# Gated convolution mixer and product-key expert layer with norms

A Trainium2 kernel in raw Bass, and a series of changes to it. Each change is traced through the code, then its result is given.

The sync queue streams weight units through a four-slot ring `raw`. The scalar engine makes `w_hi` and GPSIMD makes `w_lo`, or the vector engine does in the value phase; the tensor engine then sums three products per chunk in PSUM, and the scalar engine takes most results out. The vector engine runs the taps of conv_b, the dot products over rows that GPSIMD gathers by indirect DMA, and the weighted sums of value rows. The last 128 tokens take the gathered path, while the other 416 run densely over all experts. Counting semaphores, raised by each producer and waited on with `wait_ge`, order the engines, the rings and the PSUM banks.

## The inputs

The reference program's inputs, by name, type and shape:

~~~text
x_prompt: float32 [1, 512, 1024]
x_sample: float32 [1, 32, 1024]
cache_conv_a: float32 [1, 1, 2, 512]
cache_conv_b: float32 [1, 1, 30, 512]
norm_mix_g: float32 [1, 1024]
w_in: float32 [1, 1024, 2560]
conv_a_w: float32 [1, 3, 512]
conv_b_w: float32 [1, 31, 512]
conv_b_b: float32 [1, 512]
conv_norm_g: float32 [1, 512]
conv_norm_b: float32 [1, 512]
out_norm_a_g: float32 [1, 512]
out_norm_b_g: float32 [1, 512]
w_out: float32 [1, 1024, 1024]
norm_ffn_g: float32 [1, 1024]
w_q: float32 [1, 1024, 2048]
sub_keys: float32 [1, 8, 2, 128, 128]
u_experts: float32 [1, 16384, 1024]
v_experts: float32 [1, 16384, 1024]
final_norm_g: float32 [1024]
~~~

## The kernel

This version passes the check below. Parts that the changes do not touch are left out, as marked.

~~~python
from contextlib import ExitStack
import concourse.bass as bass
from concourse import mybir
F32 = mybir.dt.float32
F32R = mybir.dt.float32r
U32 = mybir.dt.uint32
I32 = mybir.dt.int32
F16 = mybir.dt.float16
ALU = mybir.AluOpType
ACT = mybir.ActivationFunctionType
AX_X = mybir.AxisListType.X
P = 128
D = 1024
KC = D // P
T_PROMPT, T_SAMPLE = 512, 32
T = T_PROMPT + T_SAMPLE
HALF = T // 2
WIDTH = 512
WC = WIDTH // P
TAPS_A, TAPS_B = 3, 31
HIST_A, HIST_B = TAPS_A - 1, TAPS_B - 1
PAD_A = 2 * HIST_A + T
PAD_B = 2 * HIST_B + T
HEADS, TOPK, NKEYS = 8, 16, 128
TILES = (T + P - 1) // P
EPS = 1e-6
POOL_Y = 3
Y_PIECES = ((POOL_Y, 5), (0, 2), (5, 7), (2, POOL_Y), (7, KC))
POOL_SQ = 3
SQ_X = KC - POOL_SQ
SQ_H = SQ_X + 3 * WC
SQ_Y = SQ_H + KC + 2
XQ = 4
RING = 4
N_IN, N_OUT, N_Q = 5 * WC, KC, 2 * HEADS
N_U = NKEYS
N_V = NKEYS
GROUP = 8
GROUPS = N_V // GROUP
QUARTER = 4
OUTPUTS = 2 * KC
FIRST_OUT = N_IN
FIRST_Q = FIRST_OUT + N_OUT
FIRST_U = FIRST_Q + N_Q
FIRST_V = FIRST_U + N_U
N_UNITS = FIRST_V + N_V
GATE_UP = 2.0 ** 14
GATHERED = 128
DENSE = T - GATHERED
DHALF = DENSE // 2
TILE_AT = tuple(t * P for t in range(TILES - 1)) + (DENSE,)
DTILES = TILES - 1
GT = 32
GTS = DENSE // GT
BATCH = 4
BATCHES = GT // BATCH
U_BEFORE = 14
U_AFTER = N_U // RING - U_BEFORE - GTS
LOW_LAP = FIRST_V // RING
SLOTS = HEADS * TOPK
ROWS_RING = 8
EARLY_HEADS = 1
DOTS_A_HEAD = 5
DOTS_A_GROUP = 6
DOTS_EARLY = (HEADS - EARLY_HEADS) * DOTS_A_HEAD
DOTS_BEFORE = DOTS_EARLY + GTS * DOTS_A_GROUP
FIRST_SUM, LAST_SUM = 3, N_V - 8
AHEAD = 3
def sums_until(v):
    return SLOTS * (min(max(v + 1, FIRST_SUM), LAST_SUM) - FIRST_SUM) // (LAST_SUM - FIRST_SUM)
def fetched_by(u):
    n = u - FIRST_U - 8
    if n < -2:
        return 0
    heads = DOTS_A_HEAD * max(7 * n // (RING * U_BEFORE - 6), 0)
    groups = DOTS_A_GROUP * max(u - FIRST_U - RING * U_BEFORE - 2, 0) // RING
    return min(min(heads, DOTS_EARLY) + groups, SLOTS) + ROWS_RING
PARAMS = {}
N_PARAMS = 0
for _name, _n in (("mix_g", KC), ("ffn_g", KC), ("final_g", KC), ("conv_a_w", WC * TAPS_A),
                  ("conv_b_w", WC * TAPS_B), ("conv_b_b", WC), ("conv_norm_g", WC), ("conv_norm_b", WC),
                  ("out_a_g", WC), ("out_b_g", WC), ("hist_a", WC * HIST_A), ("hist_b", WC * HIST_B)):
    PARAMS[_name] = N_PARAMS
    N_PARAMS += _n
CACHE_A = WC * 2 * HIST_A
N_CACHE = CACHE_A + WC * 2 * HIST_B
def build(nc, stream, x_t, params, sub_keys, u_rows, v_rows, final_g, y_t, y_rows, caches):
    gates_dram = nc.dram_tensor("gates_dram", (GTS, P, NKEYS, GT), F32, kind="Internal").ap()
    acts_dram = nc.dram_tensor("acts_dram", (N_U, P, DENSE), F32, kind="Internal").ap()
    with ExitStack() as ctx:
        def sb_in(stack, name, shape, dt=F32):
            return stack.enter_context(nc.sbuf_tensor(name, shape, dt))
        def sb(name, shape, dt=F32):
            return sb_in(ctx, name, shape, dt)
        def sem(name):
            return ctx.enter_context(nc.semaphore(name))
# ... lines 97 to 171 left out
        ps_unit = ctx.enter_context(nc.psum_tensor("ps_unit", [P, 4, 512], F32))
        ps_misc = ctx.enter_context(nc.psum_tensor("ps_misc", [P, 4, 512], F32))
# ... lines 174 to 181 left out
        act_took = sem("act_took")
        dve_took = sem("dve_took")
        consts_made = sem("consts_made")
        iota_made = sem("iota_made")
        ident_made = sem("ident_made")
        sq_made = sem("sq_made")
        x_sq_made = sem("x_sq_made")
        out_half_done = sem("out_half_done")
        late_out_done = sem("late_out_done")
        hid_made = sem("hid_made")
        sum_done = sem("sum_done")
        std_made = sem("std_made")
        sq_added = sem("sq_added")
# ... lines 195 to 253 left out
        def par_col(name, i, n=1):
            return par[:, PARAMS[name] + i:PARAMS[name] + i + n]
        def halves(ap):
            return ap.rearrange("p (a b) -> p a b", a=2)
        def half(ap, a):
            return ap[:, a * HALF:(a + 1) * HALF]
        def dhalf(ap, a):
            return ap[:, a * DHALF:(a + 1) * DHALF]
        def dense_psum(j):
            return ps_unit[:, j % 2, 0:DENSE]
# ... lines 264 to 267 left out
        def by_slot(n, a, b):
            bank = ps_misc[:, 2 + n // 2].bitcast(F16)
            return bank[:, 512 * (n % 2) + a:512 * (n % 2) + b]
        def value_psum(k):
            return (ps_unit, ps_misc)[k // 4][:, k % 4, 0:DENSE]
        def wait_split(engine, lap, j, by_dve):
            if by_dve:
                engine.wait_ge(low_made, RING * (lap - LOW_LAP) + j + 1)
            else:
                engine.wait_ge(hi_made, RING * lap + j + 1)
                engine.wait_ge(lo_made, RING * lap + j + 1)
        def unit_psum(j):
            return ps_unit[:, 2 * (j % 2):2 * (j % 2) + 2, 0:HALF]
        def sum_psum(pair_of_banks):
            return ps_misc[:, 2 * pair_of_banks:2 * pair_of_banks + 2, 0:HALF]
        def tap_product(c, k):
            at = (k + TAPS_A * (c % 2)) * PAD_A
            return nrm[:].rearrange("p k t -> p (k t)")[:, at:at + HIST_A + T]
        tap_sums = [ps_misc[:, 2 * n:2 * n + 2, :].rearrange("p b n -> p (b n)")[:, 0:HIST_B + T] for n in range(2)]
        def out_psum(q):
            return sum_psum(q - 2) if q in (2, 3) else unit_psum(q)
        @block.sync
        def _(sp):
            def load(lap, j, by_dve=False):
                if not (isinstance(lap, int) and lap == 0):
                    wait_split(sp, lap - 1, j, by_dve)
                src = stream[bass.ds(RING * lap + j, 1)].rearrange("a p n -> p (a n)")
                sp.dma_start(raw[:, j, :], src).then_inc(raw_in[j], 16)
            def load_acts(quarter, s):
                for n in range(RING):
                    sp.wait_ge(act_saved[n], 16 * (quarter + 1))
                acts = acts_dram[bass.ds(QUARTER * quarter, QUARTER)].rearrange("e p t -> p e t")
                sp.dma_start(acts_in[:, s], acts).then_inc(acts_back[s], 16)
            def load_gates(group, s):
                g = gates_dram[:, :, bass.ds(GROUP * group, GROUP), :].rearrange("g p e t -> p g (e t)")
                sp.dma_start(gates_in[:, s].rearrange("p g e t -> p g (e t)"), g).then_inc(gates_back[s], 16)
            sp.dma_start(par[:], params).then_inc(params_in, 16)
            load(0, 0)
            for q in range(XQ):
                part = slice(q * KC // XQ, (q + 1) * KC // XQ)
                sp.dma_start(hid[:, part], x_t[:, part]).then_inc(x_in[q], 16)
            for j in range(1, RING):
                load(0, j)
            first_load = FIRST_V // RING - U_AFTER + 2
            with sp.Fori(1, first_load) as lap:
                for j in range(RING):
                    load(lap, j)
            sp.wait_ge(g_saved[0], 16 * ((GTS + 1) // 2))
            sp.wait_ge(g_saved[1], 16 * (GTS // 2))
            for s in range(2):
                load_gates(s, s)
                for j in range(RING):
                    load(first_load + s, j)
                load_acts(s, s)
            sp.wait_ge(act_took, N_IN + N_Q)
            sp.dma_start(gain_rows, final_g.rearrange("p (k n) -> p k n", k=KC)).then_inc(gain_in, 16)
            for lap in range(first_load + 2, FIRST_V // RING + 2):
                for j in range(RING):
                    load(lap, j, lap > LOW_LAP)
            def value_group(pair_lap, s, gates_too=True):
                group = 2 * pair_lap + s
                for q in range(2):
                    sp.wait_ge(prod_made, GROUP * group + QUARTER * (q + 1))
                    load_acts(2 * group + q + 2, q)
                    if q and gates_too:
                        load_gates(group + 2, s)
                    for j in range(RING):
                        load(FIRST_V // RING + 2 * group + q + 2, j, True)
# ... lines 336 to 342 left out
            sp.wait_ge(y_saved, 16 * 2 * len(Y_PIECES))
            sp.wait_ge(cache_saved, 16)
        @block.gpsimd
        def _(pool):
# ... lines 347 to 349 left out
            nc.gpsimd.memset(ident[:], 0.0).then_inc(ident_made, 1)
            pool.wait_ge(ident_made, 1)
            nc.gpsimd.affine_select(out=ident[:], in_=ident[:], compare_op=ALU.not_equal, fill=1.0, base=0,
                                    pattern=[[-1, P]], channel_multiplier=1).then_inc(ident_made, 1)
            def split_low(lap, j):
                pool.wait_ge(raw_in[j], 16 * (lap + 1))
                pool.wait_ge(hi_made, RING * lap + j + 1)
                if not (isinstance(lap, int) and lap == 0):
                    pool.wait_ge(unit_done, RING * (lap - 1) + j + 1)
                nc.gpsimd.tensor_tensor(w_lo[:, j, :], raw[:, j, :], w_hi[:, j, :].bitcast(F32),
                                        ALU.subtract).then_inc(lo_made, 1)
            steps = [0]
            def step(ins):
                ins.then_inc(pool_step, 1)
                steps[0] += 1
                pool.wait_ge(pool_step, steps[0])
            def times(out, a, b):
                return nc.gpsimd.tensor_tensor(out, a, b, ALU.mult)
            def plus(out, a, b):
                return nc.gpsimd.tensor_tensor(out, a, b, ALU.add)
            rstd_2 = std[:]
            split_low(0, 0)
            for k in range(KC - POOL_SQ, KC):
                pool.wait_ge(x_in[k * XQ // KC], 16)
                times(sq[:, k], hid[:, k], hid[:, k]).then_inc(x_sq_made, 1)
            split_low(0, 1)
            for u in range(N_IN):
                if u == 0:
                    split_low(0, 2)
                    split_low(0, 3)
                    pool.wait_ge(rstd_made, 1)
                elif 1 < u < N_IN - 1:
                    split_low((u + 2) // RING, (u + 2) % RING)
                if u == 2:
                    step(times(rstd_2, rstd[:], rstd[:]))
                c, part = (u - 2 * WC) // 3, (u - 2 * WC) % 3
                pool.wait_ge(act_took, u + 1)
                if u == 0:
                    continue
                if u < 2 * WC:
                    times(proj[:, u], proj[:, u], rstd[:]).then_inc(in_scaled, 1)
                    continue
                h, cc, b = (proj[:, 2 * WC + 3 * c + n] for n in range(3))
                if part == 1:
                    step(times(h, h, rstd_2))
                    pool.wait_ge(pads_ready, 1)
                    times(pad_a[:, c, HIST_A:HIST_A + T_PROMPT], h[:, 0:T_PROMPT], cc[:, 0:T_PROMPT])
                    times(pad_a[:, c, 2 * HIST_A + T_PROMPT:PAD_A], h[:, T_PROMPT:T],
                          cc[:, T_PROMPT:T]).then_inc(pad_a_made, 1)
                if part == 2:
                    times(b, b, rstd[:]).then_inc(pool_step, 1)
                    pool.wait_ge(taps_made, c + 1)
                    taps = [tap_product(c, k) for k in range(TAPS_A)]
                    plus(taps[0], taps[0], taps[1]).then_inc(pool_step, 1)
# ... lines 404 to 428 left out
            def fetch(n):
                table, s = (u_rows, v_rows)[n // SLOTS], n % SLOTS
                if n >= ROWS_RING:
                    pool.wait_ge(row_used, n - ROWS_RING + 1)
                nc.gpsimd.indirect_dma_start(
                    out=rows[:, n % ROWS_RING, :], out_offset=None, in_=table,
                    in_offset=bass.IndirectOffsetOnAxis(ap=expert[:, s:s + 1], axis=0),
                ).then_inc(row_in[n % ROWS_RING], 16)
# ... lines 437 to 453 left out
        def _(pe):
            def unit(lap, j, hi, lo, chunk_ready=None):
                u = RING * lap + j
                pe.wait_ge(hi_made, u + 1)
                pe.wait_ge(lo_made, u + 1)
                out = unit_psum(j)
                for k in range(KC):
                    if chunk_ready:
                        chunk_ready(k)
                    for n, (w, m) in enumerate(((w_hi, hi), (w_hi, lo), (w_lo, hi))):
                        for a in range(2):
                            last = nc.tensor.matmul(out[:, a, :], w[:, j, k * P:(k + 1) * P],
                                                    m[:, k, a * HALF:(a + 1) * HALF],
                                                    start=(k == 0 and n == 0), stop=(k == KC - 1 and n == 2))
                last.then_inc(unit_done, 1)
            def channel_sum(src, ks, chunks, to, n_sq=None):
                for k in ks:
                    if n_sq is not None:
                        pe.wait_ge(sq_made, n_sq + k + 1)
                    for a in range(2):
                        last = nc.tensor.matmul(sum_psum(to)[:, a, :], ones[:], src(k)[:, a * HALF:(a + 1) * HALF],
                                                start=(k == 0), stop=(k == chunks - 1))
                    if k == chunks - 1:
                        last.then_inc(sum_done, 1)
            def total(squares, n, last_made, to, halves_of=(0, 1)):
                for src, last_one in ((squares[:, 0], False), (squares[:, KC - 1], True)):
                    if last_one:
                        pe.wait_ge(*last_made)
                    else:
                        pe.wait_ge(sq_added, n)
                    for a in halves_of:
                        last = nc.tensor.matmul(sum_psum(to)[:, a, :], ones[:], half(src, a),
                                                start=not last_one, stop=last_one)
                last.then_inc(sum_done, 1)
            def x_ready(k):
                pe.wait_ge(mov_hi_made, k + 1)
                pe.wait_ge(mov_lo_made, k + 1)
            def squares_ready(k):
                for at, n, made, src in ((2, POOL_SQ, x_sq_made, sq[:, KC - 1]), (KC - 3, 1, sq_added, sq[:, 0])):
                    if k == at:
                        pe.wait_ge(made, n)
                        for a in range(2):
                            last = nc.tensor.matmul(sum_psum(0)[:, a, :], ones[:], half(src, a),
                                                    start=(k == 2), stop=(k != 2))
                        if k != 2:
                            last.then_inc(sum_done, 1)
            pe.wait_ge(consts_made, 2)
            for j in range(RING):
                if j >= 2:
                    pe.wait_ge(act_took, j - 1)
                unit(0, j, mov_hi, mov_lo, (x_ready, squares_ready, None, None)[j])
            with pe.Fori(1, N_IN // RING) as lap:
                for j in range(RING):
                    pe.wait_ge(act_took, RING * lap + j - 1)
                    unit(lap, j, mov_hi, mov_lo)
            def out_unit(group, n):
                j = n % RING
                ready = KC + group * WC if n == 0 else None
                u = FIRST_OUT + group * WC + n
                pe.wait_ge(hi_made, u + 1)
                pe.wait_ge(lo_made, u + 1)
                for o in range(2):
                    q = KC * group + 2 * n + o
                    if q in (2, 3):
                        pe.wait_ge(std_made, 5 - q)
                    elif q > 3:
                        pe.wait_ge(dve_took, q - 3 if q < 6 else q - 1)
                    out = out_psum(q)
                    for k in range(WC):
                        if ready and o == 0:
                            pe.wait_ge(mov_hi_made, ready + k + 1)
                            pe.wait_ge(mov_lo_made, ready + k + 1)
                        for m, (w, mov) in enumerate(((w_hi, mov_hi), (w_hi, mov_lo), (w_lo, mov_hi))):
                            for a in range(2):
                                at = (WC * o + k) * P
                                last = nc.tensor.matmul(out[:, a, :], w[:, j, at:at + P],
                                                        mov[:, WC * group + k, a * HALF:(a + 1) * HALF],
                                                        start=(k == 0 and m == 0), stop=(k == WC - 1 and m == 2))
                    last.then_inc(unit_done if o else out_half_done, 1)
            pe.wait_ge(conv_b_made, WC)
            channel_sum(lambda c: proj[:, 2 * c], range(WC), WC, 0)
            channel_sum(lambda c: sq[:, c], range(WC), WC, 1, SQ_X + WC - 1)
            pe.wait_ge(a_added, 1)
            pe.wait_ge(sq_made, SQ_X + 2 * WC)
            channel_sum(lambda n: sq[:, (WC, KC - 1)[n]], range(2), 2, 0)
            pe.wait_ge(act_took, N_IN)
            out_unit(0, 0)
# ... lines 541 to 546 left out
            for n in range(WC - 1):
                out_unit(1, n)
            pe.wait_ge(hi_made, FIRST_Q)
            pe.wait_ge(lo_made, FIRST_Q)
            for a in range(2):
                for o in range(2):
                    if a == 0:
                        pe.wait_ge(dve_took, OUTPUTS - 3 + o)
                    for k in range(WC):
                        for m, (w, mov) in enumerate(((w_hi, mov_hi), (w_hi, mov_lo), (w_lo, mov_hi))):
                            at = (WC * o + k) * P
                            last = nc.tensor.matmul(unit_psum(o)[:, a, :], w[:, RING - 1, at:at + P],
                                                    half(mov[:, WC + k], a),
                                                    start=(k == 0 and m == 0), stop=(k == WC - 1 and m == 2))
                    last.then_inc(unit_done if a and o else late_out_done, 1)
            total(sq, 2, (sq_made, SQ_H + KC), 0, (0,))
            total(sq, 3, (sq_made, SQ_H + KC + 2), 0, (1,))
# ... lines 564 to 593 left out
            def key_view(head, s, side):
                return keys[:, bass.ds(2 * head + side, 1), :].rearrange("p a n -> p (a n)")
# ... lines 596 to 618 left out
            def u_unit(lap, j):
                pe.wait_ge(act_took, N_IN + N_Q + RING * lap + j - 1)
                wait_split(pe, FIRST_U // RING + lap, j, False)
                for k in range(KC):
                    for n, (w, m) in enumerate(((w_hi, mov_hi), (w_hi, mov_lo), (w_lo, mov_hi))):
                        last = nc.tensor.matmul(dense_psum(j), w[:, j, k * P:(k + 1) * P], m[:, k, 0:DENSE],
                                                start=(k == 0 and n == 0), stop=(k == KC - 1 and n == 2))
                last.then_inc(unit_done, 1)
# ... lines 627 to 633 left out
            def turn(n):
                for t in range(DTILES):
                    src = (ij, gate_parts)[n // 2][:, n % 2, t].rearrange("p h k -> p (h k)")
                    last = nc.tensor.transpose(by_slot(n, t * P, (t + 1) * P), src, ident_half[:])
                last.then_inc(turned, 1)
# ... lines 639 to 654 left out
            def gate_group(tg):
                for j in range(RING):
                    gate_batch(tg, 2 * j)
                    gate_batch(tg, 2 * j + 1)
                    u_unit(tg + U_BEFORE, j)
# ... lines 660 to 665 left out
            def value_ready(lap, j):
                wait_split(pe, FIRST_V // RING + lap, j, True)
                pe.wait_ge(prod_lo_made, RING * lap + j + 1)
            def value_chunk(k, j, out, part, first=False, last=False):
                for n, (w, m) in enumerate(((w_hi, prod_hi), (w_hi, prod_lo), (w_lo, prod_hi))):
                    ins = nc.tensor.matmul(out, w[:, j, k * P:(k + 1) * P], m[:, j, part],
                                           start=(first and n == 0), stop=(last and n == 2))
                return ins
            def value_unit(lap, j, first=False, closing=None):
                value_ready(lap, j)
                for k in range(KC):
                    last = value_chunk(k, j, value_psum(k), slice(0, DENSE), first, last=(k == closing))
                last.then_inc(unit_done, 1)
# ... lines 679 to 694 left out
            def last_total(a):
                for k, made, n in ((0, sq_added, 4), (KC - 1, sq_made, SQ_Y + KC + a)):
                    pe.wait_ge(made, n)
                    last = nc.tensor.matmul(ps_unit[:, 2 + a, 0:DHALF], ones[:], dhalf(sq_f[:, k], a),
                                            start=(k == 0), stop=(k == KC - 1))
                last.then_inc(sum_done, 1)
# ... lines 701 to 710 left out
        def _(act):
            def split_high(lap, j):
                lap, j = lap + j // RING, j % RING
                act.wait_ge(raw_in[j], 16 * (lap + 1))
                if not (isinstance(lap, int) and lap == 0):
                    act.wait_ge(unit_done, RING * (lap - 1) + j + 1)
                nc.scalar.activation(w_hi[:, j, :], raw[:, j, :], ACT.Copy).then_inc(hi_made, 1)
            def take(lap, j, out, func=ACT.Copy):
                act.wait_ge(unit_done, RING * lap + j + 1)
                nc.scalar.activation(halves(out), unit_psum(j % RING), func).then_inc(act_took, 1)
            def root(n, to, scale):
                act.wait_ge(sum_done, n)
                nc.scalar.activation(halves(std[:]), sum_psum(to), ACT.Sqrt, bias=eps[:], scale=scale).then_inc(std_made, 1)
            split_high(0, 0)
            act.wait_ge(params_in, 16)
            for k in range(KC):
                act.wait_ge(x_in[k * XQ // KC], 16)
                nc.scalar.activation(mov_hi[:, k], hid[:, k], ACT.Copy,
                                     scale=par_col("mix_g", k)).then_inc(mov_hi_made, 1)
            split_high(0, 1)
            for k in range(KC - POOL_SQ):
                nc.scalar.activation(sq[:, k], hid[:, k], ACT.Square).then_inc(sq_made, 1)
            split_high(0, 2)
            split_high(0, 3)
            take(0, 0, proj[:, 0])
            root(1, 0, 1.0 / D)
            def gates_of(c):
                act.wait_ge(in_scaled, 2 * c + 1)
                nc.scalar.activation(proj[:, 2 * c + 1], proj[:, 2 * c + 1], ACT.Sigmoid).then_inc(sigmoid_made, 1)
            def taps_of(c):
                act.wait_ge(pad_a_made, c + 1)
                for k in range(TAPS_A):
                    last = nc.scalar.activation(tap_product(c, k), pad_a[:, c, k:k + HIST_A + T], ACT.Copy,
                                                scale=par_col("conv_a_w", c * TAPS_A + k))
                last.then_inc(taps_made, 1)
            def squares_a(c):
                act.wait_ge(ya_made, c + 1)
                nc.scalar.activation(sq[:, WC + c], proj[:, 2 * WC + 3 * c], ACT.Square).then_inc(sq_made, 1)
            def group_high(c, src, gain):
                nc.scalar.activation(mov_hi[:, c], src, ACT.Copy, scale=gain).then_inc(mov_hi_made, 1)
            for u in range(N_IN):
                c, part = (u - 2 * WC) // 3, (u - 2 * WC) % 3
# ... lines 753 to 826 left out
            def q_unit(lap, j, split=True):
                if split:
                    split_high(FIRST_Q // RING + lap, j + 2)
                take(FIRST_Q // RING + lap, j, q_ring[:, j])
# ... lines 831 to 849 left out
            def spill(lap, j):
                act.wait_ge(act_took, N_IN + N_Q + RING * lap + j + 1)
                dst = acts_dram[bass.ds(RING * lap + j, 1)].rearrange("a p t -> p (a t)")
                act.dma_start(dst, act_ring[:, j % 2]).then_inc(act_saved[j], 16)
            def u_unit(lap, j, first=False, between=None):
                split_high(FIRST_U // RING + lap, j + 2)
                if not first:
                    act.wait_ge(act_saved[(j + 2) % RING], 16 * (lap + j // 2))
                if between:
                    between()
                act.wait_ge(unit_done, FIRST_U + RING * lap + j + 1)
                nc.scalar.activation(act_ring[:, j % 2], dense_psum(j), ACT.Gelu).then_inc(act_took, 1)
                spill(lap, j)
# ... lines 863 to 870 left out
            def exponents(n, t0, t1):
                act.wait_ge(shifted, n + 1)
                nc.scalar.activation(gate[:, t0 * HEADS:t1 * HEADS], gate[:, t0 * HEADS:t1 * HEADS],
                                     ACT.Exp).then_inc(exp_made, 1)
# ... lines 875 to 882 left out
            def take_gates(tg, s, b):
                act.wait_ge(g_done, BATCHES * tg + b + 1)
                nc.scalar.activation(gates[:, s, :, BATCH * b:BATCH * (b + 1)].rearrange("p i t -> p t i"),
                                     ps_misc[:, b % 2, :].rearrange("p (t i) -> p t i", t=BATCH),
                                     ACT.Copy, scale=1.0 / GATE_UP).then_inc(g_took, 1)
            def gate_group(tg):
                s = tg % 2
                for j in range(RING):
                    def between():
                        if j == 0 and tg > 1:
                            act.wait_ge(g_saved[s], 16 * (tg // 2))
                        take_gates(tg, s, 2 * j)
                        take_gates(tg, s, 2 * j + 1)
# ... lines 896 to 899 left out
                gate_group(tg)
            def product_high(v):
                act.wait_ge(prod_made, v + 1)
                if v >= RING:
                    act.wait_ge(unit_done, FIRST_V + v - RING + 1)
                nc.scalar.activation(prod_hi[:, v % RING], prod[:, v % 2], ACT.Copy).then_inc(prod_hi_made, 1)
            for lap in range(N_U // RING - U_AFTER, N_U // RING):
                for j in range(RING):
                    u_unit(lap, j)
                    if lap == N_U // RING - 1 and j < AHEAD:
                        product_high(j)
            act.wait_ge(unit_done, FIRST_V)
            for v in range(N_V):
                if v < N_V - 2:
                    split_high(FIRST_V // RING, v + 2)
                if v < N_V - AHEAD:
                    product_high(v + AHEAD)
                if v == 0:
                    act.wait_ge(row_used, SLOTS)
                    nc.scalar.activation(gelu[:], dots[:], ACT.Gelu).then_inc(gelu_made, 1)
                if v == LAST_SUM + 2:
                    act.wait_ge(row_sum_made, 1)
                    nc.scalar.activation(row_std[:], row_sum[:], ACT.Sqrt, bias=eps[:],
                                         scale=1.0 / D).then_inc(row_std_made, 1)
            for k in range(KC - 1):
                act.wait_ge(dve_took, OUTPUTS + k + 1)
                nc.scalar.activation(sq_f[:, k], hid[:, k, 0:DENSE], ACT.Square).then_inc(sq_made, 1)
                if k < POOL_Y:
                    nc.scalar.activation(y_sb[:, k], hid[:, k, 0:DENSE], ACT.Copy,
                                         scale=par_col("final_g", k)).then_inc(y_gained, 1)
            for a in range(2):
                act.wait_ge(late_took, a + 1)
                nc.scalar.activation(dhalf(sq_f[:, KC - 1], a), dhalf(hid[:, KC - 1], a), ACT.Square).then_inc(sq_made, 1)
                act.wait_ge(sum_done, 8 + a)
                nc.scalar.activation(dhalf(std[:], a), ps_unit[:, 2 + a, 0:DHALF], ACT.Sqrt, bias=eps[:],
# ... lines 935 to 944 left out
        def _(dve):
            count = {"n": 0, "loop": 0}
            def step(ins):
                ins.then_inc(dve_step, 1)
                count["n"] += 1
            def settle():
                dve.wait_ge(dve_step, count["n"] + count["loop"])
            def settle_for_max():
                settle()
                dve.sem_inc(dve_step, 1)
                count["n"] += 1
            def mov_low(n0, k, src, gain):
                dve.wait_ge(mov_hi_made, n0 + 1)
                nc.vector.scalar_tensor_tensor(out=mov_lo[:, k], in0=src, scalar=gain, in1=mov_hi[:, k].bitcast(F32),
                                               op0=ALU.mult, op1=ALU.subtract).then_inc(mov_lo_made, 1)
            def add_square(squares, k, n_sq=None):
                if n_sq:
                    dve.wait_ge(sq_made, n_sq)
                settle()
                ins = nc.vector.tensor_tensor(squares[:, 0], squares[:, 0], squares[:, k], ALU.add)
                if k == KC - 2:
                    ins.then_inc(sq_added, 1)
                else:
                    step(ins)
            def reciprocal(n, out):
                dve.wait_ge(std_made, n)
                nc.vector.reciprocal(out, std[:]).then_inc(rstd_made, 1)
            dve.wait_ge(params_in, 16)
            nc.vector.memset(pad_a[:, :, 0:HIST_A], 0.0)
            nc.vector.memset(pad_b[:, :, 0:HIST_B], 0.0)
# ... lines 975 to 977 left out
                                  par_col("hist_b", 0, WC * HIST_B).rearrange("p (c n) -> p c n", c=WC)
                                  ).then_inc(pads_ready, 1)
            for k in range(KC):
                dve.wait_ge(x_in[k * XQ // KC], 16)
                mov_low(k, k, hid[:, k], par_col("mix_g", k))
            for k in range(1, KC - 1):
                if k < SQ_X:
                    dve.wait_ge(sq_made, k + 1)
                else:
                    dve.wait_ge(x_sq_made, k + 1 - SQ_X)
                add_square(sq, k)
            reciprocal(1, rstd[:])
            dve.wait_ge(pads_ready, 1)
            def conv_b(c):
                n = HIST_B + T
                def tap(k, at=0, m=n):
                    return pad_b[:, c, at + k:at + k + m], par_col("conv_b_w", c * TAPS_B + k)
                step(nc.vector.tensor_scalar(tap_sums[0], *tap(0), par_col("conv_b_b", c), ALU.mult, ALU.add))
                step(nc.vector.tensor_scalar(tap_sums[1], *tap(1), None, ALU.mult))
                for k in range(2, TAPS_B - 1):
                    x, w = tap(k)
                    dve.wait_ge(dve_step, count["n"] - 1)
                    step(nc.vector.scalar_tensor_tensor(out=tap_sums[k % 2], in0=x, scalar=w, in1=tap_sums[k % 2],
                                                        op0=ALU.mult, op1=ALU.add))
                dve.wait_ge(dve_step, count["n"] - 1)
                pieces = ((0, 0, T_PROMPT), (T_PROMPT + HIST_B, T_PROMPT, T_SAMPLE))
                for at, to, m in pieces:
                    x, w = tap(TAPS_B - 1, at, m)
                    last = nc.vector.scalar_tensor_tensor(out=proj[:, 2 * c, to:to + m], in0=x, scalar=w,
                                                          in1=tap_sums[0][:, at:at + m], op0=ALU.mult, op1=ALU.add)
                step(last)
                settle()
                for at, to, m in pieces:
                    last = nc.vector.tensor_tensor(proj[:, 2 * c, to:to + m], proj[:, 2 * c, to:to + m],
                                                   tap_sums[1][:, at:at + m], ALU.add)
                last.then_inc(conv_b_made, 1)
            for c in range(WC):
                if c == 0:
                    dve.wait_ge(act_took, 1)
                    dve.wait_ge(rstd_made, 1)
                    step(nc.vector.tensor_tensor(proj[:, 0], proj[:, 0], rstd[:], ALU.mult))
# ... lines 1019 to 1034 left out
            for c in range(WC):
                nc.vector.tensor_tensor(proj[:, 2 * c], proj[:, 2 * c], mean, ALU.subtract).then_inc(centred, 1)
            for c in range(1, WC - 1):
                dve.wait_ge(sq_made, SQ_X + c + 1)
                ins = nc.vector.tensor_tensor(sq[:, WC], sq[:, WC], sq[:, WC + c], ALU.add)
                if c < WC - 2:
# ... lines 1041 to 1127 left out
            LOWEST = -3.0e38
            def dot(n):
                dve.wait_ge(row_in[n % ROWS_RING], 16 * (n // ROWS_RING + 1))
                if n == 0:
                    dve.wait_ge(rows_placed, 1)
                nc.vector.tensor_tensor_reduce(out=rows[:, n % ROWS_RING, :], in0=rows[:, n % ROWS_RING, :], in1=x_rows,
                                               scale=1.0, scalar=0.0, op0=ALU.mult, op1=ALU.add,
                                               accum_out=dots[:, n:n + 1]).then_inc(row_used, 1)
            def add_row(s):
                n = SLOTS + s
                dve.wait_ge(row_in[n % ROWS_RING], 16 * (n // ROWS_RING + 1))
                dve.wait_ge(row_used, n)
                nc.vector.scalar_tensor_tensor(out=sums[:], in0=rows[:, n % ROWS_RING, :], scalar=weight[:, s:s + 1],
                                               in1=sums[:], op0=ALU.mult, op1=ALU.add).then_inc(row_used, 1)
# ... lines 1142 to 1224 left out
            def dense_pairs(head, between=lambda at: None):
                dve.wait_ge(scores_took, head + 1)
                best_pairs(head, scores[:, head], 0, DTILES, between)
# ... lines 1228 to 1239 left out
            def dots_of(head, at):
                first = DOTS_A_HEAD * (head - EARLY_HEADS)
                for n in range(first + DOTS_A_HEAD * at // 3, first + DOTS_A_HEAD * (at + 1) // 3):
                    dot(n)
# ... lines 1244 to 1253 left out
            def split_low(u):
                lap, j = u // RING, u % RING
                dve.wait_ge(raw_in[j], 16 * (lap + 1))
                dve.wait_ge(hi_made, u + 1)
                dve.wait_ge(unit_done, u - RING + 1)
                nc.vector.tensor_tensor(w_lo[:, j, :], raw[:, j, :], w_hi[:, j, :].bitcast(F32),
                                        ALU.subtract).then_inc(low_made, 1)
            def hot_batch(n):
# ... lines 1262 to 1265 left out
                def by_token(m):
                    at = by_slot(m, BATCH * n, BATCH * (n + 1)).rearrange("p (g x) -> p g x", x=2)
                    return at.unsqueeze(2).broadcast_to(hots)
# ... lines 1269 to 1272 left out
                nc.vector.tensor_tensor(gated_hi[:, s], hot_i[:, s], by_token(2), ALU.mult)
                nc.vector.tensor_tensor(gated_lo[:, s], hot_i[:, s], by_token(3), ALU.mult).then_inc(hot_made, 1)
            done = [DOTS_EARLY]
            def dots_to(n):
                while done[0] < n:
                    dot(done[0])
                    done[0] += 1
# ... lines 1280 to 1283 left out
            def product(v):
                q, g = v // QUARTER, v // GROUP
                if v % QUARTER == 0:
                    dve.wait_ge(acts_back[q % 2], 16 * (q // 2 + 1))
                if v % GROUP == 0:
                    dve.wait_ge(gates_back[g % 2], 16 * (g // 2 + 1))
                if v > 1:
                    dve.wait_ge(prod_lo_made, v - 1)
                nc.vector.tensor_tensor(prod[:, v % 2].rearrange("p (g t) -> p g t", g=GTS),
                                        acts_in[:, q % 2, v % QUARTER].rearrange("p (g t) -> p g t", g=GTS),
                                        gates_in[:, g % 2, :, v % GROUP, :], ALU.mult).then_inc(prod_made, 1)
            def product_low(v):
                dve.wait_ge(prod_hi_made, v + 1)
                if v >= RING:
                    dve.wait_ge(unit_done, FIRST_V + v - RING + 1)
                nc.vector.tensor_tensor(prod_lo[:, v % RING], prod[:, v % 2], prod_hi[:, v % RING].bitcast(F32),
                                        ALU.subtract).then_inc(prod_lo_made, 1)
            dots_to(SLOTS)
            for v in range(AHEAD):
                product(v)
                if v:
                    product_low(v - 1)
            product_low(AHEAD - 1)
            split_low(FIRST_V)
            split_low(FIRST_V + 1)
            def split_next(u):
                if u + 2 < N_UNITS:
                    split_low(u + 2)
            summed = 0
            for v in range(N_V):
                if v < N_V - AHEAD:
                    product(v + AHEAD)
                if v == FIRST_SUM - 1:
                    dve.wait_ge(gelu_made, 1)
                    dve.wait_ge(gate_made, 2)
                    nc.vector.tensor_tensor(weight[:], gelu[:],
                                            gate[:, DTILES * HEADS:].rearrange("p h k -> p (h k)"),
                                            ALU.mult).then_inc(weight_made, 1)
                    dve.wait_ge(weight_made, 1)
                while summed < sums_until(v):
                    add_row(summed)
                    summed += 1
                split_next(FIRST_V + v)
                if v < N_V - AHEAD:
                    product_low(v + AHEAD)
                if v == LAST_SUM + 1:
                    dve.wait_ge(row_used, 2 * SLOTS)
                    nc.vector.tensor_tensor_reduce(out=rows[:, 0, :], in0=sums[:], in1=sums[:], scale=1.0, scalar=0.0,
                                                   op0=ALU.mult, op1=ALU.add, accum_out=row_sum[:]
                                                   ).then_inc(row_sum_made, 1)
                if v == LAST_SUM + 3:
# ... lines 1335 to 1338 left out
                    nc.vector.scalar_tensor_tensor(out=y_rows_sb, in0=sums[:].rearrange("p (k n) -> p k n", k=KC),
                                                   scalar=row_rstd[:], in1=gain_rows, op0=ALU.mult,
                                                   op1=ALU.mult).then_inc(y_rows_made, 1)
            def add_last_square(k):
                dve.wait_ge(sq_made, SQ_Y + k + 1)
                settle()
                ins = nc.vector.tensor_tensor(sq_f[:, 0], sq_f[:, 0], sq_f[:, k], ALU.add)
                if k == KC - 2:
                    ins.then_inc(sq_added, 1)
                else:
                    step(ins)
            dve.wait_ge(unit_done, N_UNITS - RING)
            step(nc.vector.tensor_tensor(hid[:, KC - 1, 0:DENSE], hid[:, KC - 1, 0:DENSE], value_psum(KC - 1), ALU.add))
            for k in range(KC - 1):
# ... lines 1353 to 1373 left out
def kernel(x_prompt, x_sample, cache_conv_a, cache_conv_b, norm_mix_g, w_in, conv_a_w, conv_b_w, conv_b_b,
# ... lines 1375 to 1379 left out
    def columns(w):
        w = np.asarray(w).reshape(KC, P, -1, P)
        return w.transpose(2, 1, 0, 3).reshape(-1, P, KC * P)
    def per_channel(a, chunks):
        a = np.asarray(a).reshape(chunks, P, -1)
        return a.transpose(1, 0, 2).reshape(P, -1)
# ... lines 1386 to 1406 left out
    ins = [nc.dram_tensor(name, a.shape, mybir.dt.from_np(a.dtype), kind="ExternalInput").ap()
           for name, a in arrays.items()]
    y_t = nc.dram_tensor("y_t", (P, KC, DENSE), F32, kind="ExternalOutput").ap()
    y_rows = nc.dram_tensor("y_rows", (GATHERED, D), F32, kind="ExternalOutput").ap()
    caches = nc.dram_tensor("caches", (P, N_CACHE), F32, kind="ExternalOutput").ap()
# ... lines 1412 to 1414 left out
    def cache(at, hist, which):
        c = got["caches"][:, at:at + WC * 2 * hist].reshape(P, WC, 2, hist)[:, :, which]
        return np.ascontiguousarray(c.transpose(2, 1, 0).reshape(1, 1, hist, WIDTH))
# ... lines 1418 to 1420 left out
~~~

## The check

Each version is built for the chip and then run in the instruction-level simulator with its race detector on. The run must end, and the outputs must be finite and agree with the reference within bounds. A version can fail by a data race (a PSUM bank conflict among them), a semaphore race, a deadlock, NaN or inf, wrong values, a read of memory that it has not written, or a refusal by the build. The simulator fills memory that was never written with NaN and refuses most reads of bytes that still belong to an earlier tile.

## Change 1, to the kernel above

This one passes the check and is taken as given; some later changes start from it.

~~~diff
--- before.py
+++ after.py
@@ -65,16 +65,20 @@
 DOTS_EARLY = (HEADS - EARLY_HEADS) * DOTS_A_HEAD
 DOTS_BEFORE = DOTS_EARLY + GTS * DOTS_A_GROUP
 FIRST_SUM, LAST_SUM = 3, N_V - 8
+EARLY_SUMS = 12
+GELU_LAP = U_BEFORE + GTS + 3
 AHEAD = 3
 def sums_until(v):
-    return SLOTS * (min(max(v + 1, FIRST_SUM), LAST_SUM) - FIRST_SUM) // (LAST_SUM - FIRST_SUM)
+    n = min(max(v + 1, FIRST_SUM), LAST_SUM) - FIRST_SUM
+    return EARLY_SUMS + (SLOTS - EARLY_SUMS) * n // (LAST_SUM - FIRST_SUM)
 def fetched_by(u):
     n = u - FIRST_U - 8
     if n < -2:
         return 0
     heads = DOTS_A_HEAD * max(7 * n // (RING * U_BEFORE - 6), 0)
     groups = DOTS_A_GROUP * max(u - FIRST_U - RING * U_BEFORE - 2, 0) // RING
-    return min(min(heads, DOTS_EARLY) + groups, SLOTS) + ROWS_RING
+    sums = 3 * max(u - FIRST_U - RING * GELU_LAP - 2, 0) // 2
+    return min(min(heads, DOTS_EARLY) + groups, SLOTS) + ROWS_RING + min(sums, EARLY_SUMS)
 PARAMS = {}
 N_PARAMS = 0
 for _name, _n in (("mix_g", KC), ("ffn_g", KC), ("final_g", KC), ("conv_a_w", WC * TAPS_A),
@@ -283,7 +287,8 @@
         def tap_product(c, k):
             at = (k + TAPS_A * (c % 2)) * PAD_A
             return nrm[:].rearrange("p k t -> p (k t)")[:, at:at + HIST_A + T]
-        tap_sums = [ps_misc[:, 2 * n:2 * n + 2, :].rearrange("p b n -> p (b n)")[:, 0:HIST_B + T] for n in range(2)]
+        assert 2 * TAPS_A * PAD_A + PAD_B <= KC * T
+        odd_sum = nrm[:].rearrange("p k t -> p (k t)")[:, 2 * TAPS_A * PAD_A:2 * TAPS_A * PAD_A + PAD_B]
         def out_psum(q):
             return sum_psum(q - 2) if q in (2, 3) else unit_psum(q)
         @block.sync
@@ -530,8 +535,9 @@
                                                         mov[:, WC * group + k, a * HALF:(a + 1) * HALF],
                                                         start=(k == 0 and m == 0), stop=(k == WC - 1 and m == 2))
                     last.then_inc(unit_done if o else out_half_done, 1)
-            pe.wait_ge(conv_b_made, WC)
-            channel_sum(lambda c: proj[:, 2 * c], range(WC), WC, 0)
+            for c in range(WC):
+                pe.wait_ge(conv_b_made, c + 1)
+                channel_sum(lambda c: proj[:, 2 * c], (c,), WC, 0)
             channel_sum(lambda c: sq[:, c], range(WC), WC, 1, SQ_X + WC - 1)
             pe.wait_ge(a_added, 1)
             pe.wait_ge(sq_made, SQ_X + 2 * WC)
@@ -903,9 +909,12 @@
                 if v >= RING:
                     act.wait_ge(unit_done, FIRST_V + v - RING + 1)
                 nc.scalar.activation(prod_hi[:, v % RING], prod[:, v % 2], ACT.Copy).then_inc(prod_hi_made, 1)
+            def gelu_of_dots():
+                act.wait_ge(row_used, SLOTS)
+                nc.scalar.activation(gelu[:], dots[:], ACT.Gelu).then_inc(gelu_made, 1)
             for lap in range(N_U // RING - U_AFTER, N_U // RING):
                 for j in range(RING):
-                    u_unit(lap, j)
+                    u_unit(lap, j, between=gelu_of_dots if (lap, j) == (GELU_LAP, 0) else None)
                     if lap == N_U // RING - 1 and j < AHEAD:
                         product_high(j)
             act.wait_ge(unit_done, FIRST_V)
@@ -914,9 +923,6 @@
                     split_high(FIRST_V // RING, v + 2)
                 if v < N_V - AHEAD:
                     product_high(v + AHEAD)
-                if v == 0:
-                    act.wait_ge(row_used, SLOTS)
-                    nc.scalar.activation(gelu[:], dots[:], ACT.Gelu).then_inc(gelu_made, 1)
                 if v == LAST_SUM + 2:
                     act.wait_ge(row_sum_made, 1)
                     nc.scalar.activation(row_std[:], row_sum[:], ACT.Sqrt, bias=eps[:],
@@ -992,24 +998,21 @@
                 n = HIST_B + T
                 def tap(k, at=0, m=n):
                     return pad_b[:, c, at + k:at + k + m], par_col("conv_b_w", c * TAPS_B + k)
-                step(nc.vector.tensor_scalar(tap_sums[0], *tap(0), par_col("conv_b_b", c), ALU.mult, ALU.add))
-                step(nc.vector.tensor_scalar(tap_sums[1], *tap(1), None, ALU.mult))
+                sums = (conv[:, 0:n], odd_sum[:, 0:n])
+                step(nc.vector.tensor_scalar(sums[0], *tap(0), par_col("conv_b_b", c), ALU.mult, ALU.add))
+                step(nc.vector.tensor_scalar(sums[1], *tap(1), None, ALU.mult))
                 for k in range(2, TAPS_B - 1):
                     x, w = tap(k)
                     dve.wait_ge(dve_step, count["n"] - 1)
-                    step(nc.vector.scalar_tensor_tensor(out=tap_sums[k % 2], in0=x, scalar=w, in1=tap_sums[k % 2],
+                    step(nc.vector.scalar_tensor_tensor(out=sums[k % 2], in0=x, scalar=w, in1=sums[k % 2],
                                                         op0=ALU.mult, op1=ALU.add))
-                dve.wait_ge(dve_step, count["n"] - 1)
-                pieces = ((0, 0, T_PROMPT), (T_PROMPT + HIST_B, T_PROMPT, T_SAMPLE))
-                for at, to, m in pieces:
+                settle()
+                step(nc.vector.tensor_tensor(sums[0], sums[0], sums[1], ALU.add))
+                settle()
+                for at, to, m in ((0, 0, T_PROMPT), (T_PROMPT + HIST_B, T_PROMPT, T_SAMPLE)):
                     x, w = tap(TAPS_B - 1, at, m)
                     last = nc.vector.scalar_tensor_tensor(out=proj[:, 2 * c, to:to + m], in0=x, scalar=w,
-                                                          in1=tap_sums[0][:, at:at + m], op0=ALU.mult, op1=ALU.add)
-                step(last)
-                settle()
-                for at, to, m in pieces:
-                    last = nc.vector.tensor_tensor(proj[:, 2 * c, to:to + m], proj[:, 2 * c, to:to + m],
-                                                   tap_sums[1][:, at:at + m], ALU.add)
+                                                          in1=conv[:, at:at + m], op0=ALU.mult, op1=ALU.add)
                 last.then_inc(conv_b_made, 1)
             for c in range(WC):
                 if c == 0:
@@ -1299,6 +1302,13 @@
                 nc.vector.tensor_tensor(prod_lo[:, v % RING], prod[:, v % 2], prod_hi[:, v % RING].bitcast(F32),
                                         ALU.subtract).then_inc(prod_lo_made, 1)
             dots_to(SLOTS)
+            dve.wait_ge(gelu_made, 1)
+            dve.wait_ge(gate_made, 2)
+            nc.vector.tensor_tensor(weight[:], gelu[:], gate[:, DTILES * HEADS:].rearrange("p h k -> p (h k)"),
+                                    ALU.mult).then_inc(weight_made, 1)
+            dve.wait_ge(weight_made, 1)
+            for s in range(EARLY_SUMS):
+                add_row(s)
             for v in range(AHEAD):
                 product(v)
                 if v:
@@ -1309,7 +1319,7 @@
             def split_next(u):
                 if u + 2 < N_UNITS:
                     split_low(u + 2)
-            summed = 0
+            summed = EARLY_SUMS
             for v in range(N_V):
                 if v < N_V - AHEAD:
                     product(v + AHEAD)
~~~

## Change 2, on top of change 1

~~~diff
--- before.py
+++ after.py
@@ -77,8 +77,7 @@
         return 0
     heads = DOTS_A_HEAD * max(7 * n // (RING * U_BEFORE - 6), 0)
     groups = DOTS_A_GROUP * max(u - FIRST_U - RING * U_BEFORE - 2, 0) // RING
-    sums = 3 * max(u - FIRST_U - RING * GELU_LAP - 2, 0) // 2
-    return min(min(heads, DOTS_EARLY) + groups, SLOTS) + ROWS_RING + min(sums, EARLY_SUMS)
+    return min(min(heads, DOTS_EARLY) + groups, SLOTS) + ROWS_RING
 PARAMS = {}
 N_PARAMS = 0
 for _name, _n in (("mix_g", KC), ("ffn_g", KC), ("final_g", KC), ("conv_a_w", WC * TAPS_A),
@@ -909,12 +908,9 @@
                 if v >= RING:
                     act.wait_ge(unit_done, FIRST_V + v - RING + 1)
                 nc.scalar.activation(prod_hi[:, v % RING], prod[:, v % 2], ACT.Copy).then_inc(prod_hi_made, 1)
-            def gelu_of_dots():
-                act.wait_ge(row_used, SLOTS)
-                nc.scalar.activation(gelu[:], dots[:], ACT.Gelu).then_inc(gelu_made, 1)
             for lap in range(N_U // RING - U_AFTER, N_U // RING):
                 for j in range(RING):
-                    u_unit(lap, j, between=gelu_of_dots if (lap, j) == (GELU_LAP, 0) else None)
+                    u_unit(lap, j)
                     if lap == N_U // RING - 1 and j < AHEAD:
                         product_high(j)
             act.wait_ge(unit_done, FIRST_V)
@@ -923,6 +919,9 @@
                     split_high(FIRST_V // RING, v + 2)
                 if v < N_V - AHEAD:
                     product_high(v + AHEAD)
+                if v == 0:
+                    act.wait_ge(row_used, SLOTS)
+                    nc.scalar.activation(gelu[:], dots[:], ACT.Gelu).then_inc(gelu_made, 1)
                 if v == LAST_SUM + 2:
                     act.wait_ge(row_sum_made, 1)
                     nc.scalar.activation(row_std[:], row_sum[:], ACT.Sqrt, bias=eps[:],
@@ -1302,13 +1301,6 @@
                 nc.vector.tensor_tensor(prod_lo[:, v % RING], prod[:, v % 2], prod_hi[:, v % RING].bitcast(F32),
                                         ALU.subtract).then_inc(prod_lo_made, 1)
             dots_to(SLOTS)
-            dve.wait_ge(gelu_made, 1)
-            dve.wait_ge(gate_made, 2)
-            nc.vector.tensor_tensor(weight[:], gelu[:], gate[:, DTILES * HEADS:].rearrange("p h k -> p (h k)"),
-                                    ALU.mult).then_inc(weight_made, 1)
-            dve.wait_ge(weight_made, 1)
-            for s in range(EARLY_SUMS):
-                add_row(s)
             for v in range(AHEAD):
                 product(v)
                 if v:
@@ -1319,7 +1311,7 @@
             def split_next(u):
                 if u + 2 < N_UNITS:
                     split_low(u + 2)
-            summed = EARLY_SUMS
+            summed = 0
             for v in range(N_V):
                 if v < N_V - AHEAD:
                     product(v + AHEAD)
~~~

The change returns gelu and weight to the value loop, drops the add_row calls before it, starts summed at 0 and takes the sums term out of fetched_by, while sums_until keeps EARLY_SUMS. Two things are to be checked: whether the gather engine fetches each row in time for the add_row that waits on its row_in, and whether weight is written before the first add_row that sums_until admits.

`fetched_by` now tops out at SLOTS + ROWS_RING = 136, so rows 0 to 135 lie within its count. add_row(0) uses row 128 in ring slot 0 and waits for `row_in[0]` to reach 16 * 17 = 272. fetch(128) needs `row_used` at 121, which dots_to(SLOTS) supplies. The call's other wait, `dve.wait_ge(row_used, n)` with n = 128, is also met once the dots are done. Neither wait has anything to do with `weight`.

At v = 0 the vector engine issues product(3) and skips the block under `if v == FIRST_SUM - 1`, which is for v = 2. It then meets `while summed < sums_until(v)`. In sums_until(0) the clamp gives n = 3 - 3 = 0, so the result is EARLY_SUMS + 0 = 12, while `summed` is 0. add_row(0) is therefore issued in trip 0 and reads `weight[:, 0:1]`.

The product that writes `weight`, with its wait on `weight_made`, comes two trips later on the same in-order queue. The read takes bytes that no write to `weight` has yet filled; a chip would scale the row by whatever they held before.

Verdict: it reads memory that it has not written, or goes out of bounds.

Result: the version read memory that it had not written, or went out of bounds.

~~~text
RuntimeError: Attempt to read data for sbuf tensor weight (id: 41) accessed memory that's potentially conflicting with
  - pad_a (line 95, 
~~~

## Change 3, on top of change 1

~~~diff
--- before.py
+++ after.py
@@ -65,20 +65,16 @@
 DOTS_EARLY = (HEADS - EARLY_HEADS) * DOTS_A_HEAD
 DOTS_BEFORE = DOTS_EARLY + GTS * DOTS_A_GROUP
 FIRST_SUM, LAST_SUM = 3, N_V - 8
-EARLY_SUMS = 12
-GELU_LAP = U_BEFORE + GTS + 3
 AHEAD = 3
 def sums_until(v):
-    n = min(max(v + 1, FIRST_SUM), LAST_SUM) - FIRST_SUM
-    return EARLY_SUMS + (SLOTS - EARLY_SUMS) * n // (LAST_SUM - FIRST_SUM)
+    return SLOTS * (min(max(v + 1, FIRST_SUM), LAST_SUM) - FIRST_SUM) // (LAST_SUM - FIRST_SUM)
 def fetched_by(u):
     n = u - FIRST_U - 8
     if n < -2:
         return 0
     heads = DOTS_A_HEAD * max(7 * n // (RING * U_BEFORE - 6), 0)
     groups = DOTS_A_GROUP * max(u - FIRST_U - RING * U_BEFORE - 2, 0) // RING
-    sums = 3 * max(u - FIRST_U - RING * GELU_LAP - 2, 0) // 2
-    return min(min(heads, DOTS_EARLY) + groups, SLOTS) + ROWS_RING + min(sums, EARLY_SUMS)
+    return min(min(heads, DOTS_EARLY) + groups, SLOTS) + ROWS_RING
 PARAMS = {}
 N_PARAMS = 0
 for _name, _n in (("mix_g", KC), ("ffn_g", KC), ("final_g", KC), ("conv_a_w", WC * TAPS_A),
@@ -909,12 +905,9 @@
                 if v >= RING:
                     act.wait_ge(unit_done, FIRST_V + v - RING + 1)
                 nc.scalar.activation(prod_hi[:, v % RING], prod[:, v % 2], ACT.Copy).then_inc(prod_hi_made, 1)
-            def gelu_of_dots():
-                act.wait_ge(row_used, SLOTS)
-                nc.scalar.activation(gelu[:], dots[:], ACT.Gelu).then_inc(gelu_made, 1)
             for lap in range(N_U // RING - U_AFTER, N_U // RING):
                 for j in range(RING):
-                    u_unit(lap, j, between=gelu_of_dots if (lap, j) == (GELU_LAP, 0) else None)
+                    u_unit(lap, j)
                     if lap == N_U // RING - 1 and j < AHEAD:
                         product_high(j)
             act.wait_ge(unit_done, FIRST_V)
@@ -923,6 +916,9 @@
                     split_high(FIRST_V // RING, v + 2)
                 if v < N_V - AHEAD:
                     product_high(v + AHEAD)
+                if v == 0:
+                    act.wait_ge(row_used, SLOTS)
+                    nc.scalar.activation(gelu[:], dots[:], ACT.Gelu).then_inc(gelu_made, 1)
                 if v == LAST_SUM + 2:
                     act.wait_ge(row_sum_made, 1)
                     nc.scalar.activation(row_std[:], row_sum[:], ACT.Sqrt, bias=eps[:],
@@ -1302,13 +1298,6 @@
                 nc.vector.tensor_tensor(prod_lo[:, v % RING], prod[:, v % 2], prod_hi[:, v % RING].bitcast(F32),
                                         ALU.subtract).then_inc(prod_lo_made, 1)
             dots_to(SLOTS)
-            dve.wait_ge(gelu_made, 1)
-            dve.wait_ge(gate_made, 2)
-            nc.vector.tensor_tensor(weight[:], gelu[:], gate[:, DTILES * HEADS:].rearrange("p h k -> p (h k)"),
-                                    ALU.mult).then_inc(weight_made, 1)
-            dve.wait_ge(weight_made, 1)
-            for s in range(EARLY_SUMS):
-                add_row(s)
             for v in range(AHEAD):
                 product(v)
                 if v:
@@ -1319,7 +1308,7 @@
             def split_next(u):
                 if u + 2 < N_UNITS:
                     split_low(u + 2)
-            summed = EARLY_SUMS
+            summed = 0
             for v in range(N_V):
                 if v < N_V - AHEAD:
                     product(v + AHEAD)
~~~

The change removes EARLY_SUMS and GELU_LAP, restores the earlier sums_until and fetched_by, and leaves gelu, weight and all add_row calls to the value loop. Two things are to be checked: whether sums_until admits no add_row before weight is made at v == FIRST_SUM - 1, and whether fetched_by releases every row that dots_to(SLOTS) needs before the scalar engine waits on row_used for gelu.

sums_until(v) is 0 for v = 0, 1 and 2, because max(v + 1, 3) - 3 is 0; at v = 3 it is 128 * 1 // 117 = 1. The block at v = 2 waits for `gelu_made` and `gate_made`, writes `weight`, and waits for `weight_made` to reach 1, which only that write raises. It stands ahead of the while loop in its trip. The first add_row, at v = 3, is issued after that wait.

`fetched_by` gives 35 for the heads from u = 102 on; at u = 159 the groups add 6 * 57 // 4 = 85, and with the ring's 8 the count is 128. That u is below FIRST_V = 172, the unit count the scalar engine waits for before its value loop. fetch(127) needs `row_used` at 120, which the first 120 dots give without any later scalar work. The vector engine issues product(0) only after dots_to(SLOTS), and product_high(3) waits for `prod_made` 4 ahead of the Gelu. So `row_used` already stands at 128 there, and `gelu_made` is raised.

Verdict: it passes the check.

Result: the version passed the check.

## Change 4, on top of change 3

~~~diff
--- before.py
+++ after.py
@@ -531,9 +531,8 @@
                                                         mov[:, WC * group + k, a * HALF:(a + 1) * HALF],
                                                         start=(k == 0 and m == 0), stop=(k == WC - 1 and m == 2))
                     last.then_inc(unit_done if o else out_half_done, 1)
-            for c in range(WC):
-                pe.wait_ge(conv_b_made, c + 1)
-                channel_sum(lambda c: proj[:, 2 * c], (c,), WC, 0)
+            pe.wait_ge(conv_b_made, WC)
+            channel_sum(lambda c: proj[:, 2 * c], range(WC), WC, 0)
             channel_sum(lambda c: sq[:, c], range(WC), WC, 1, SQ_X + WC - 1)
             pe.wait_ge(a_added, 1)
             pe.wait_ge(sq_made, SQ_X + 2 * WC)
~~~

The change replaces the per-chunk waits and channel_sum calls over proj with one wait for conv_b_made to reach WC and one channel_sum over all WC chunks. Two things are to be checked: whether conv_b_made can reach WC without the vector engine needing later tensor engine work, and whether sum_psum(0) stays untouched by other instructions from the group's first matmul until its sum_done increment.

conv_b raises `conv_b_made` once, on its last instruction, so four calls bring it to WC = 4. Inside, its waits are on `dve_step`; chunk 0 is preceded by waits for `act_took` 1 and `rstd_made` 1. gates_of(c) works on `proj[:, 2 * c + 1]` and conv_b writes `proj[:, 2 * c]`, so c up to 3 concerns units 0 to 7. At this wait the tensor engine has issued units 0 to 19 and passed `act_took` 18 for the last of them. The sum behind `rstd_made` was closed in squares_ready during unit 1. The loop taken out waited for 4 as well, and its first three channel_sum calls raise no semaphore, so the wait holds back no tensor work that the vector engine needs.

`sum_psum(0)` is banks 0 and 1 of `ps_misc`. channel_sum without `n_sq` issues its eight matmuls with no wait between them; k = 0 carries start, and k = 3 carries stop and raises `sum_done`. conv_b holds its sums in `conv` and `odd_sum`, outside PSUM. The earlier reader, root(1, 0, ...), finished before `std_made` let reciprocal(1) raise `rstd_made`, hence before chunk 0. The next channel_sum targets banks 2 and 3. The group closes undisturbed.

Verdict: it passes the check.

Result: the version passed the check.
